# A change to a kernel

A Trainium2 kernel in raw Bass. Each change is traced through the code before it is run; then its result is given, and at the end why.

## The inputs

From the reference program:

~~~python
D_MODEL = 1024
BATCH = 1
SEQ = 512
DEPTH = 2
CHUNK = 64
Q_BLOCK = 128
EPS = 1e-6
NEG_INF = -1e30
MLA_HEADS = 8
QK_NOPE = 64
QK_ROPE = 32
V_HEAD = 64
Q_LORA = 256
KV_LORA = 128
ROPE_THETA = 10000.0
MLA_WIDTH = MLA_HEADS * V_HEAD
POOL_WINDOWS = (2, 4, 8, 16)
POOL_GROUPS = 4
POOL_GROUP_DIM = 64
POOL_WIDTH = POOL_GROUPS * POOL_GROUP_DIM
POOL_MAX_WIN = 16
SGU_BLOCK = 128
SGU_GROUPS = 4
SGU_GROUP_DIM = 64
SGU_WIDTH = SGU_GROUPS * SGU_GROUP_DIM
CONV_K = 3
CONV_WIDTH = 256
N_BRANCH = 4
D_FF = ((8 * D_MODEL + 3 * 256 - 1) // (3 * 256)) * 256
IN_SIZES = (Q_LORA, KV_LORA, QK_ROPE, POOL_WIDTH, SGU_WIDTH, SGU_WIDTH,
            CONV_WIDTH, CONV_WIDTH, CONV_WIDTH, N_BRANCH * D_MODEL)
IN_WIDTH = sum(IN_SIZES)
DEPTH_2 = 1
GRID_W = 64
CTX_LEN = 256
NA_HEADS = 8
NA_HEAD_DIM = 64
NA_WIN_ROWS = 8
NA_WIN_COLS = 16
GLA_HEADS = 4
GLA_DK = 64
GLA_DV = 128
GLA_GATE_RANK = 16
GLA_GATE_TAU = 16.0
GLA_LOG_ALPHA_MIN = -1.0
GLA_CHUNK = 64
N_MOD = 6
def setup_inputs(seed=0):
    out = dict(first_inputs(seed))
    for name, value in second_inputs(seed + 1).items():
        if name != "x":
            out[name + "_2"] = value
    return out
def setup_inputs(seed=0):
    import zlib
    import numpy as np
    out = dict(_drawn_inputs(seed))
    spreads = {}
    factors = {'g_cq': 7.263,
     'g_ckv': 4.575,
     'ctx_2': 5.787,
     'c_ctx_2': 3.493,
     'b_mod_2': 6.276,
     'norm1_g_2': 8.0,
     'norm2_g_2': 8.0,
     'na_q_norm_g_2': 8.0,
     'na_k_norm_g_2': 8.0,
     'na_rpb_2': 8.0,
     'gla_w_alpha_2': 6.223,
     'gla_b_alpha_2': 4.224,
     'gla_norm_g_2': 8.0,
     'w_branch_na_2': 2.981}
    for name, (base, spread) in spreads.items():
        noise = np.random.default_rng([zlib.crc32(name.encode()), seed]).standard_normal(out[name].shape)
        drawn = base * np.exp(spread * noise) if base else spread * noise
        out[name] = __import__('jax').numpy.asarray(drawn.astype(out[name].dtype))
    for name, factor in factors.items():
        out[name] = (out[name] * factor).astype(out[name].dtype)
    return out
~~~

## The kernel

This version passes the check below. Parts that the changes do not touch are left out, as marked.

~~~python
import numpy as np
import concourse.bass as bass
from concourse import mybir
from contextlib import ExitStack
F32 = mybir.dt.float32
F32R = mybir.dt.float32r
ALU = mybir.AluOpType
ACT = mybir.ActivationFunctionType
AXX = mybir.AxisListType.X
P, S, D, KT, TT = 128, 512, 1024, 8, 4
DEPTH, HEADS, FT, CTX = 2, 8, 22, 256
EPS = 1e-6
SCALE_MLA = (64 + 32) ** -0.5
BL = 140
B_CQ, B_KR, B_PIN, B_SU, B_SV, B_CVC, B_CVX, B_CVB = 0, (3, 5), (4, 6), 7, 9, 11, 13, 16
B_UQN, B_UQR, B_UKV, B_HEAD, B_BRA, B_OUT, B_FFN, B_DOWN = 15, 18, 19, 20, 52, 64, 72, 116
# ... lines 17 to 58 left out
S_GLA, S_NAQ, S_NAK, S_BA, S_WA, N_SECOND = 1426, 1427, 1428, 1429, 1433, 1433 + 512
M_SHIFT1, M_GATE1, M_SHIFT2, M_SHIFT1C = (0, 0), (0, 8), (0, 16), (0, 24)
M_SCALE1, M_SCALE2, M_GATE2, M_SCALE1C = (1, 0), (1, 8), (1, 16), (1, 24)
G_PRE_MIX, G_CQ, G_CKV, POOL_SCALE, G_SGU, CONV_W, G_POST_MIX, G_PRE_FFN, G_POST_FFN = 0, 8, 10, 11, 13, 15, 21, 29, 37
W_POOL, W_SGU, B_SGU, N_PARAM = 45, 45 + 256, 45 + 256 + 512, 45 + 256 + 512 + 256
C_IDENT, C_ONES, C_ROPE, C_INV, C_WIN, C_EPS, C_MASKQ, C_MASKK, N_CONST = 0, 128, 256, 768, 800, 802, 803, 931, 1059
class Count:
    def __init__(self, sem):
        self.sem, self.base, self.n, self.outer = sem, 0, 0, []
    def inc(self, ins):
        ins.then_inc(self.sem, 1)
        self.n += 1
    def value(self):
        return self.base + self.n
    def enter(self, reg, per):
        self.outer.append((self.base, self.n, per))
        self.base, self.n = self.base + self.n + per * reg, 0
    def leave(self, rounds):
        base, n, per = self.outer.pop()
        assert self.n == per, (self.sem, self.n, per)
        self.base, self.n = base, n + per * rounds
def build(nc, io):
    NB = io["weights"].shape[0]
    ctx = ExitStack()
    with ctx:
# ... lines 84 to 88 left out
        def keep(name, shape, dt=F32):
            t = at(name, shape, top[0], dt)
            top[0] += (nbytes(shape) + 63) // 64 * 64
            return t
        resid = keep("resid", [P, KT, S])
# ... lines 94 to 97 left out
        tmp = keep("tmp", [P, 4, S])
        params_at = top[0]
        params = keep("params", [P, N_PARAM])
        const = keep("const", [P, N_CONST])
        spread = keep("spread", [P, 8, P])
        root, rroot = keep("root", [P, 8]), keep("rroot", [P, 8])
        root_c, rroot_c = keep("root_c", [P, 8]), keep("rroot_c", [P, 8])
        ss_v, root_v, rroot_v = keep("ss_v", [P, 4]), keep("root_v", [P, 4]), keep("rroot_v", [P, 4])
        mx, negmax, rowsum, rinv = (keep(n, [P, 4]) for n in ("mx", "negmax", "rowsum", "rinv"))
# ... lines 107 to 112 stand in the diff
        root_q, rroot_q, q_scale = keep("root_q", [P, 32]), keep("rroot_q", [P, 32]), keep("q_scale", [P, 8, TT])
        q_scale_st = keep("q_scale_st", [P, 2, TT])
        root_o, rroot_o = keep("root_o", [P, 16]), keep("rroot_o", [P, 16])
        totals, decay = keep("totals", [P, 4, 8]), keep("decay", [P, 4, 8])
# ... lines 117 to 149 left out
        rows, rows_pos = region(phase)
        f_hi = at("f_hi", [P, FT, S], rows_pos[0], F32R)
        f_lo = at("f_lo", [P, FT, S], rows_pos[0] + FT * S * 4, F32R)
# ... lines 153 to 159 stand in the diff
        rstd_row, root_row = squares
        KB = 1024
        second_at = (nc.sbuf_usable_end - N_SECOND * 4) // 64 * 64
# ... lines 163 to 182 left out
        bias = lay("bias", [P, 2, 16, 64], 48)
# ... lines 184 to 197 left out
        ident, ones = const[:, C_IDENT:C_IDENT + P], const[:, C_ONES:C_ONES + P]
        rope = const[:, C_ROPE:C_ROPE + S]
        inv16 = const[:, C_INV:C_INV + 32].rearrange("p (c t) -> p c t", c=2)
        eps = const[:, C_EPS:C_EPS + 1]
# ... lines 202 to 204 left out
        def col(start, j):
            return params[:, start + j:start + j + 1]
        bank = [ctx.enter_context(nc.psum_tensor(f"bank{i}", [P, 512], F32)) for i in range(8)]
        def sem(name):
            return ctx.enter_context(nc.semaphore(name))
        const_loaded, params_loaded = sem("const_loaded"), sem("params_loaded")
        x_loaded = [sem(f"x_loaded{k}") for k in range(KT)]
        raw_loaded = [sem("raw_loaded0"), sem("raw_loaded1")]
# ... lines 213 to 220 stand in the diff
            "cq_ss", "cq_root", "cq_spread", "cq_bc", "cqn_t", "cqn_hi", "cqn_lo"))
        pooled_ready, sv_root, vn_ready, conv_ready, small_done, sgu_ready, br_hi_ready, br_lo_ready, q_rope_ready, \
            k_rope_ready = (sem(n) for n in (
                "pooled_ready", "sv_root", "vn_ready", "conv_ready", "small_done", "sgu_ready", "br_hi_ready",
                "br_lo_ready", "q_rope_ready", "k_rope_ready"))
        staged, scored, negmax_ready, prob_ready, prob_turned, prob_t_ready, pv_done, acc_ready = (sem(n) for n in (
            "staged", "scored", "negmax_ready", "prob_ready", "prob_turned", "prob_t_ready", "pv_done", "acc_ready"))
        turned, turn_hi, mrg_ready, mrg_hi_ready, mrg_lo_ready = (sem(n) for n in (
            "turned", "turn_hi", "mrg_ready", "mrg_hi_ready", "mrg_lo_ready"))
# ... lines 230 to 238 stand in the diff
        neg_ready, exp_ready, ln_ready, totals_ready, decay_ready, exps_ready, exp_step, exps_done, kend_ready, \
            qk_ready = (sem(n) for n in (
                "neg_ready", "exp_ready", "ln_ready", "totals_ready", "decay_ready", "exps_ready", "exp_step",
                "exps_done", "kend_ready", "qk_ready"))
        k_rope_2, q_rope_2, k_root, k_spread, q_root, o_root, o_spread, att_ready, y_t, y_hi_ready, y_lo_ready = (
            sem(n) for n in ("k_rope_2", "q_rope_2", "k_root", "k_spread", "q_root", "o_root", "o_spread", "att_ready",
                             "y_t", "y_hi_ready", "y_lo_ready"))
        bias_loaded = [sem("bias_loaded0"), sem("bias_loaded1")]
        na_staged, na_scored, na_negmax, na_prob_ready, na_turned, na_prob_t_ready, na_pv, bias_used = (
            sem(n) for n in ("na_staged", "na_scored", "na_negmax", "na_prob_ready", "na_turned", "na_prob_t_ready",
                             "na_pv", "bias_used"))
        k_squares = sem("k_squares")
# ... lines 251 to 263 left out
        def _(sp):
            weights = io["weights"]
            mods = io["mods"]
            def load(b, j):
                sp.wait_ge(blocks_split, b + 1)
                sp.dma_start(w_raw[:, j, :], weights[b]).then_inc(raw_loaded[j], 16)
            for k in range(KT):
                sp.dma_start(resid[:, k, :], io["x"][k]).then_inc(x_loaded[k], 16)
            with sp.Fori(0, DEPTH) as l:
# ... lines 273 to 284 stand in the diff
            with sp.Fori(B2 // 2, NB // 2) as i:
                for j in range(2):
                    load(2 * i + j, j)
            for b in range(NB // 2 * 2, NB):
                load(b, b % 2)
# ... lines 290 to 313 left out
        def _(pe):
# ... lines 315 to 324 left out
            def take(b):
                pe.wait_ge(blocks_split, b + 3)
# ... lines 327 to 341 stand in the diff
            def x_norm_sums(n, between=None):
                for k in range(KT):
                    x_norm_sum(n, k)
                    if between is not None:
                        between(k)
# ... lines 347 to 444 left out
            with pe.Fori(0, DEPTH) as l:
# ... lines 446 to 576 left out
                merging(l, BL * l + B_BRA, use, merge_1)
                w_out(l, BL * l + B_OUT, use, merge_1)
                y_norm_sums(2 * l)
                y_norm_spread(2 * l)
                ffn(BL * l + B_FFN, 16 * l + 8, lambda b: use("ffn", b, 0, l), lambda b: use("down", b, 0, l), FT * l,
                    norm=2 * l + 1)
                def mod_sums(j0, n):
# ... lines 584 to 596 stand in the diff
            def part(ins):
                ins.then_inc(part_done, 1)
            def context(name_c, slot, lo=False):
# ... lines 600 to 853 left out
            w_out(DEPTH, B2_OUT, use_2, merge_2, B2_OUT % 2)
            x_norm_sums(2 * DEPTH + 1)
            ffn(B2_FFN, 16 * DEPTH + 8, lambda b: use_2("ffn", b, 0, 0), lambda b: use_2("down", b, 0, 0), FT * DEPTH,
                B2_FFN % 2)
        @block.scalar
        def _(act):
            run = nc.scalar.activation
# ... lines 861 to 875 stand in the diff
                    act.wait_ge(x_summed, 8 * n + k + 1)
                    run(squares[k % 2], resid[:, k, :], ACT.Square).then_inc(x_sq, 1)
            def x_norm(n):
                act.wait_ge(x_summed, 8 * n + 8 + 2)
                run(root_row, bank[7][:, :], ACT.Sqrt, bias=eps, scale=1.0 / D).then_inc(x_root, 1)
            def apply_hi(l):
                for k in range(KT):
                    act.wait_ge(t_ready, 8 * l + k + 1)
                    run(act_hi[:, k, :], tmp[:, k % 4, :], ACT.Copy).then_inc(hi_ready, 1)
            def ffn(b0, ordinal, f0):
                with act.Fori(0, FT // 2) as i:
                    for j in range(2):
# ... lines 888 to 890 left out
                        run(f_hi[:, 2 * i + j, :], tmp[:, 2 + j, :], ACT.Copy).then_inc(f_hi_ready, 1)
            def ffn_scaled(b0, ordinal, f0):
                with act.Fori(0, FT // 2) as i:
                    for j in range(2):
# ... lines 895 to 897 left out
                        run(f_hi[:, 2 * i + j, :], tmp[:, 2 + j, :], ACT.Copy).then_inc(f_hi_ready, 1)
            def merging(l, b_bra, which, at):
                at_hi, _, gates, _, m_hi, _, _ = at
                for f in range(4):
                    act.wait_ge(turned, 4 * l + f + 1)
                    run(at_hi[:, f, :], bank[f][:, :], ACT.Copy).then_inc(turn_hi, 1)
                with act.Fori(0, 2) as i:
                    for pr in range(2):
# ... lines 906 to 910 left out
                        for j in range(2):
                            m = 4 * i + 2 * pr + j
# ... lines 913 to 918 stand in the diff
            run(cs[:, :, :], cs[:, :, :], ACT.Silu).then_inc(cs_ready, 1)
            x_squares(0, lambda k: act.wait_ge(x_ready, k + 1))
            x_norm(0)
            with act.Fori(0, DEPTH) as l:
                act.wait_ge(x_ready, 16 * l + 8)
                act.dma_start(params[:, :], io["params"][l]).then_inc(params_loaded, 16)
                apply_hi(l)
                for u in range(3):
                    act.wait_ge(blocks_done, BL * l + B_CQ + u + 1)
                    run(cq_raw[:, u, :], bank[u][:, :], ACT.Copy)
                    run(tmp[:, u, :], bank[u][:, :], ACT.Square).then_inc(bank_free[u], 1)
                for u in (4, 5):
                    act.wait_ge(blocks_done, BL * l + B_PIN[u - 4] + 1)
                    run(pin[:, u - 4, 16:], bank[u % 4][:, :], ACT.Copy).then_inc(bank_free[u % 4], 1)
                act.wait_ge(cq_ss, l + 1)
                run(root_c[:, 0:4], bank[7][:, 0:4], ACT.Sqrt, bias=eps, scale=1.0 / 256)
                run(root_c[:, 4:8], bank[7][:, 4:8], ACT.Sqrt, bias=eps, scale=1.0 / 128).then_inc(cq_root, 1)
                for u in (6, 7):
                    act.wait_ge(blocks_done, BL * l + B_SU + u - 5)
                    run(s_u[:, u - 6, :], bank[u % 4][:, :], ACT.Copy).then_inc(bank_free[u % 4], 1)
                act.wait_ge(blocks_done, BL * l + B_SV + 2)
                for tt in range(TT):
                    run(cv_b[:, tt // 2, tt % 2 * 256:tt % 2 * 256 + 256], bank[tt][:, 0:256], ACT.Square, accum_out=ss_v[:, tt:tt + 1])
                    run(s_v[:, tt, :], bank[tt][:, 0:256], ACT.Copy).then_inc(bank_free[tt], 1)
                for u in range(8, 12):
                    evacuated(u, l)
                run(root_v[:, :], ss_v[:, :], ACT.Sqrt, bias=eps, scale=1.0 / 256).then_inc(sv_root, 1)
                for j in range(3):
                    act.wait_ge(cqn_t, 3 * l + j + 1)
                    run(br_hi[:, j, :], cq_raw[:, j, :], ACT.Copy).then_inc(cqn_hi, 1)
                for u in (12, 13):
                    act.wait_ge(blocks_done, BL * l + B_CVC + u - 11)
                    run(cv_c[:, u % 2, :], bank[u % 4][:, :], ACT.Copy).then_inc(bank_free[u % 4], 1)
                act.wait_ge(blocks_done, BL * l + B_UQN + 1)
                for m in range(4):
                    u = 16 + m
                    run(q_nope[:, m, :], bank[u % 4][:, :], ACT.Copy).then_inc(bank_free[u % 4], 1)
                for u in (20, 21):
                    act.wait_ge(blocks_done, BL * l + B_CVB + u - 19)
                    run(cv_b[:, u % 2, :], bank[u % 4][:, :], ACT.Copy).then_inc(bank_free[u % 4], 1)
                for m in range(4):
                    u = K_NOPE_USE[m]
                    act.wait_ge(k_nope_done, 4 * l + m + 1)
                    run(k_nope[:, m, :], bank[u % 4][:, :], ACT.Copy).then_inc(bank_free[u % 4], 1)
                act.wait_ge(blocks_done, BL * l + B_UKV + 1)
# ... lines 964 to 967 left out
                for j in range(2):
                    act.wait_ge(conv_ready, 2 * l + j + 1)
                    run(br_hi[:, 4 + j, :], tmp[:, j, :], ACT.Copy).then_inc(br_hi_ready, 1)
                for c in range(2):
# ... lines 972 to 976 left out
                    run(br_hi[:, c, :], tmp[:, 2 + c, :], ACT.Copy).then_inc(br_hi_ready, 1)
                for c in range(2):
                    act.wait_ge(sgu_ready, 4 * l + 2 * c + 2)
                    run(br_hi[:, 2 + c, :], s_u[:, c, :], ACT.Copy).then_inc(br_hi_ready, 1)
                with act.Fori(0, HEADS // 2) as i:
                    for s in range(2):
# ... lines 983 to 991 left out
                        for qt in range(TT):
                            keys, at_p = (qt + 1) * P, qt * (qt + 1) // 2 * P
                            act.wait_ge(negmax_ready, 4 * h + qt + 1)
                            run(prob[:, at_p:at_p + keys], bank[4 + qt][:, 0:keys], ACT.Exp,
                                bias=negmax[:, qt:qt + 1], scale=SCALE_MLA,
# ... lines 997 to 999 left out
                        for kt, at_t in ((1, 512), (2, 896)):
                            act.wait_ge(prob_turned, 4 * h + kt + 1)
                            run(prob_t[:, at_t:at_t + (TT - kt) * P], bank[4 + kt][:, 0:(TT - kt) * P],
# ... lines 1003 to 1009 stand in the diff
                    act.wait_ge(x_summed, 8 * (2 * l + 1) + k + 1)
# ... lines 1011 to 1018 stand in the diff
                run(dst, bank[BANK_OF[name]][part, at_col:at_col + cols], func, **kw).then_inc(bank_free[BANK_OF[name]], 1)
            act.wait_ge(ctx_loaded, 16)
            run(ctx_sq[:, :, :], ctx_raw[:, :, :], ACT.Square).then_inc(ctx_squared, 1)
            act.wait_ge(ctx_ss, 1)
            run(root_row_c[:, :], bank[6][:, 0:CTX], ACT.Sqrt, bias=eps, scale=1.0 / D).then_inc(ctx_root, 1)
            def apply_hi_mod(n, shift):
                for k in range(KT):
                    act.wait_ge(t_ready, 8 * (DEPTH + n) + k + 1)
                    run(act_hi[:, k, :], tmp[:, k % 4, :], ACT.Identity, bias=mod(shift, k)).then_inc(hi_ready, 1)
            apply_hi_mod(0, M_SHIFT1)
            for k in range(KT):
                act.wait_ge(ctx_t, k + 1)
                run(hc_hi[:, k, :], ctx_n[:, k, :], ACT.Identity, bias=mod(M_SHIFT1C, k)).then_inc(ctx_hi, 1)
# ... lines 1032 to 1041 left out
            for j in range(2):
                ready(act, f"zc{j}")
                run(la[:, 2 * j, S:S + CTX], bank[BANK_OF[f"zc{j}"]][:, 0:CTX], ACT.Identity, bias=sec(S_BA + 2 * j))
                out_of(f"zc{j}", la[:, 2 * j + 1, S:S + CTX], ACT.Identity, cols=CTX, at_col=CTX,
                       bias=sec(S_BA + 2 * j + 1))
# ... lines 1047 to 1049 left out
            run(la[:, :, :], la[:, :, :], ACT.Ln, bias=ones[:, 0:1]).then_inc(ln_ready, 1)
# ... lines 1051 to 1118 left out
            with act.Fori(0, 2) as i:
                for pr in range(2):
                    b0 = B2_NA + 6 * i + 3 * pr
                    for s in range(2):
# ... lines 1123 to 1130 left out
                        def turned_out(qt):
# ... lines 1132 to 1135 left out
                            run(na_prob_t[:, qt % 2, 4:6, :].rearrange("p t k -> p (t k)"),
                                bank[5 + 2 * (qt % 2)][:, 0:CTX], ACT.Copy).then_inc(na_prob_t_ready, 1)
# ... lines 1138 to 1155 left out
            x_squares(2 * DEPTH + 1, lambda k: act.wait_ge(bank_free[k % 4], use_2("out", k % 4, k // 4, 0) + 2))
            x_norm(2 * DEPTH + 1)
            apply_hi_mod(1, M_SHIFT2)
            ffn(B2_FFN, lambda b: use_2("ffn", b, 0, 0), FT * DEPTH)
            for k in range(KT):
                act.wait_ge(bank_free[k % 4], use_2("down", k % 4, k // 4, 0) + 2)
                act.dma_start(io["out"][k], resid[:, k, :]).then_inc(stored, 16)
            act.wait_ge(stored, 16 * KT)
# ... lines 1164 to 1193 stand in the diff
                step.inc(v.reciprocal(rstd_row, root_row))
# ... lines 1195 to 1201 stand in the diff
                        .then_inc(lo_ready, 1)
# ... lines 1203 to 1209 stand in the diff
                low(KT - 1)
            def add_rows(gains, x0, then=None):
                def scaled(k):
                    if k >= 4:
                        dve.wait_ge(x_ready, x0 + k - 3)
                    step.inc(v.scalar_tensor_tensor(tmp[:, k % 4, :], y[:, k, :], col(gains, k), bank[6][:, :],
# ... lines 1216 to 1218 left out
                for k in range(KT):
                    following = scaled(k + 1) if k < KT - 1 else None
                    dve.wait_ge(step.sem, there)
                    v.tensor_tensor(resid[:, k, :], resid[:, k, :], tmp[:, k % 4, :], ALU.add).then_inc(x_ready, 1)
# ... lines 1223 to 1227 left out
            def ffn_scaled(rstd_there, b0, ordinal, f0):
                with dve.Fori(0, FT // 2) as i:
                    for j in range(2):
                        dve.wait_ge(blocks_done, b0 + 4 * i + 2 * j + 1)
                        dve.wait_ge(f_lo_ready, f0 + 2 * i + j + 1)
                        dve.wait_ge(step.sem, rstd_there)
# ... lines 1234 to 1255 left out
            def merging(l, b_bra, which, at):
                at_hi, at_lo, gates, sums, m_hi, m_lo, _ = at
# ... lines 1258 to 1261 left out
                with dve.Fori(0, 2) as i:
                    for pr in range(2):
                        b0 = b_bra + 6 * i + 3 * pr
                        for j in range(2):
# ... lines 1266 to 1273 left out
                            v.tensor_tensor(tmp[:, 2 + j, :], sums[:, m, :], tmp[:, j, :], ALU.add)\
                                .then_inc(mrg_ready, 1)
                        for j in range(2):
                            m = 4 * i + 2 * pr + j
# ... lines 1278 to 1308 stand in the diff
            for j in range(2):
                v.memset(negmax[:, j:j + 1], 0.0).then_inc(f_lo_ready, 1)
                v.memset(rinv[:, j:j + 1], 0.0).then_inc(mrg_lo_ready, 1)
            for k in range(KT):
                dve.wait_ge(x_loaded[k], 16)
                v.memset(credit[:, 20 + k:21 + k], 0.0).then_inc(x_ready, 1)
            dve.wait_ge(x_ready, 8)
            dve.wait_ge(cs_ready, 1)
            x_norm(0)
            with dve.Fori(0, DEPTH) as l:
                step.enter(l, PER_LAYER)
# ... lines 1320 to 1327 stand in the diff
                dve.wait_ge(blocks_done, BL * l + B_KR[1] + 1)
                v.tensor_tensor(rope_scr[0:32, 0, :], bank[3][0:32, :], rope[0:32, :], ALU.mult)
# ... lines 1330 to 1332 left out
                for s in range(2):
                    last = v.tensor_tensor(k_st[64:96, s, :], rope_scr[0:32, 0, :], rope_scr[0:32, 1, :], ALU.add)
# ... lines 1335 to 1337 left out
                v.tensor_copy(spread[:, :, :], rroot_c[:, :].unsqueeze(2).to_broadcast([P, 8, P])).then_inc(cq_spread, 1)
# ... lines 1339 to 1416 left out
                with dve.Fori(0, HEADS // 2) as i:
# ... lines 1418 to 1421 left out
                    for s in range(2):
                        h = 8 * l + 2 * i + s
                        b0 = BL * l + B_HEAD + 8 * i + 4 * s
                        half = slice(64 * s, 64 * s + 64)
# ... lines 1426 to 1466 left out
                y_norm(2 * l)
                def rows_low(k):
                    dve.wait_ge(hi_ready, 8 * (2 * l + 1) + k + 1)
                    v.scalar_tensor_tensor(act_lo[:, k, :], resid[:, k, :], col(G_PRE_FFN, k),
                                           act_hi[:, k, :].bitcast(F32), ALU.mult, ALU.subtract).then_inc(lo_ready, 1)
                add_rows(G_POST_MIX, 16 * l + 8, rows_low)
# ... lines 1473 to 1479 stand in the diff
                add_rows(G_POST_FFN, 16 * l + 16)
                x_norm(2 * l + 2)
                dve.wait_ge(mods_done, l + 1)
                v.tensor_copy(mod_sb[:, l, :], bank[5][:, 0:32]).then_inc(mod_ready, 1)
                step.leave(DEPTH)
            def out_of(name, dst, other, op=ALU.mult):
                v.tensor_tensor(dst, bank[BANK_OF[name]][:, :], other, op).then_inc(bank_free[BANK_OF[name]], 1)
            dve.wait_ge(x_ready, 16 * DEPTH + 8)
            dve.wait_ge(mod_ready, DEPTH)
# ... lines 1489 to 1494 left out
            def apply_mod(a, gain, shift):
                def low(k):
                    dve.wait_ge(hi_ready, 8 * a + k + 1)
                    v.scalar_tensor_tensor(act_lo[:, k, :], tmp[:, k % 4, :], mod(shift, k),
                                           act_hi[:, k, :].bitcast(F32), ALU.add, ALU.subtract).then_inc(lo_ready, 1)
# ... lines 1500 to 1513 left out
            for k in range(KT):
                dve.wait_ge(ctx_hi, k + 1)
                v.scalar_tensor_tensor(hc_lo[:, k, :], ctx_n[:, k, :], mod(M_SHIFT1C, k),
                                       hc_hi[:, k, :].bitcast(F32), ALU.add, ALU.subtract).then_inc(ctx_lo, 1)
# ... lines 1518 to 1586 left out
            for p in range(2):
                if p == 1:
                    ready(dve, "o1")
                for d in range(2):
# ... lines 1591 to 1596 left out
                    for n in order:
                        half = n % 2
                        name = f"u{half}_{c}"
                        ready(dve, name)
                        to = n + 1 if d == 0 else n - 1
                        ins = v.scalar_tensor_tensor(
# ... lines 1603 to 1646 left out
            for h in range(4):
                dve.wait_ge(y_hi_ready, h + 1)
                ins = v.tensor_tensor(y_lo[:, h, :], o_gla[:, h, :], y_hi[:, h, :].bitcast(F32), ALU.subtract)
# ... lines 1650 to 1652 left out
            with dve.Fori(0, 2) as i:
                step.enter(i, NA_STEPS)
                for pr in range(2):
# ... lines 1656 to 1661 left out
                    for s in range(2):
# ... lines 1663 to 1666 left out
                        for qt in range(TT):
                            prob, scale = na_prob[:, qt % 2, :], q_scale_st[:, s, qt:qt + 1]
                            dve.wait_ge(na_scored, 4 * h + qt + 1)
                            dve.wait_ge(na_turned, 4 * h + qt + 1)
                            ins = v.scalar_tensor_tensor(
# ... lines 1672 to 1674 left out
                            if qt == 3:
                                ins.then_inc(bias_used, 1)
# ... lines 1677 to 1699 left out
            def add_gated(b0, per, group, stage):
                for m in range(KT):
                    dve.wait_ge(blocks_done, b0 + per * (m + 1))
                    v.scalar_tensor_tensor(resid[:, m, :], bank[m % 4][:, :], mod(group, m), resid[:, m, :],
                                           ALU.mult, ALU.add).then_inc(bank_free[m % 4], 1)
                for b in range(4):
                    dve.wait_ge(bank_free[b], use_2(stage, b, 0, 0) + 3)
            add_gated(B2_OUT, 1, M_GATE1, "out")
            x_norm(2 * DEPTH + 1)
# ... lines 1709 to 1716 stand in the diff
    return w.reshape(k // P, P, m // P, P).transpose(2, 1, 0, 3).reshape(m // P, P, k)
def k_blocks(w):
    k, c = w.shape
    n = 1024 // c
    return w.reshape(k // P // n, n, P, c).transpose(0, 2, 1, 3).reshape(-1, P, 1024)
def tiles(ts):
    ts = list(ts) + [np.zeros((P, P), np.float32)] * (-len(ts) % 8)
# ... lines 1724 to 1757 left out
def second_blocks(a):
# ... lines 1759 to 1765 left out
    ga, gb = m_blocks(m_a), m_blocks(m_b)
# ... lines 1767 to 1769 left out
        out += [ga[m:m + 2], tiles([tile_of(a["w_branch_na_2"][0], k, m + j) for j in range(2) for k in range(4)])]
    out.append(m_blocks(a["w_out_2"][0]))
# ... lines 1772 to 1777 stand in the diff
    freqs = np.float32(10000.0) ** (-np.arange(16, dtype=np.float32) / np.float32(16))
    for half, pos in ((0, t // 64), (1, t % 64)):
        ang = (pos.astype(np.float32)[:, None] * freqs).T
        cos, sin = np.cos(ang), np.sin(ang)
        for r in (32 * half, 64 + 32 * half):
# ... lines 1783 to 1785 left out
    same = j // 64 == i // 64
# ... lines 1787 to 1794 left out
    order = mod_order()
# ... lines 1796 to 1812 left out
def columns(g):
    return g.reshape(-1, P).T
# ... lines 1815 to 1842 left out
def kernel(**inputs):
# ... lines 1844 to 1846 left out
    arrays = {
        "x": a["x"][0].T.reshape(KT, P, S),
        "weights": np.concatenate([b for l in range(DEPTH) for b in layer_blocks(a, l)] + second_blocks(a)),
        "params": np.stack([layer_params(a, l) for l in range(DEPTH)]),
# ... lines 1851 to 1858 stand in the diff
    }
    arrays = {k: np.ascontiguousarray(v) for k, v in arrays.items()}
    assert arrays["weights"].shape[0] == B2 + N_EARLY + 100
    nc = bacc.Bacc("TRN2", target_bir_lowering=False, num_devices=1)
    io = {k: nc.dram_tensor(k, v.shape, F32, kind="ExternalInput").ap() for k, v in arrays.items()}
    io["out"] = nc.dram_tensor("out", (KT, P, S), F32, kind="ExternalOutput").ap()
    build(nc, io)
    r = run_bass_kernel_spmd(nc, [arrays], core_ids=[0])
    return np.ascontiguousarray(r.results[0]["out"].reshape(D, S).T)[None]
~~~

## The check

Each version is built for the chip and then run in the instruction-level simulator with its race detector on. The run must end, and the outputs must be finite and agree with the reference within bounds. A version can fail by a data race, a semaphore race, a deadlock, NaN or inf, wrong values, a read of memory that it has not written, or a refusal by the build. The simulator fills memory that was never written with NaN and refuses most reads of bytes that still belong to an earlier tile.

## Change 1, to the kernel above

~~~diff
--- before.py
+++ after.py
@@ -107,6 +107,8 @@
         credit = keep("credit", [P, 32])
         one = keep("one", [P, 8])
         cs = keep("cs", [P, 2, 8])
+        g_pre = keep("g_pre", [P, 8])
+        pick = keep("pick", [P, 8])
         mod_sb = keep("mod_sb", [P, DEPTH, 32])
         gain1, gain1_c, gain2 = keep("gain1", [P, 8]), keep("gain1_c", [P, 8]), keep("gain2", [P, 8])
         root_k, rroot_k = keep("root_k", [P, 48]), keep("rroot_k", [P, 48])
@@ -153,7 +155,7 @@
         y = at("y", [P, KT, S], act_hi_at)
         mod_acc = at("mod_acc", [P, 32, P], act_lo_at)
         high, _ = region(rows_pos[0] + 2 * FT * S * 4)
-        mod_raw = high("mod_raw", [P, 2, 1024])
+        mod_raw = high("mod_raw", [P, 4, 1024])
         root_row_c, rstd_row_c = rows("root_row_c", [P, CTX]), rows("rstd_row_c", [P, CTX])
         squares = [spread[:, 4 * j:4 * j + 4, :].rearrange("p j c -> p (j c)") for j in range(2)]
         sum_sq = tmp[:, 2, :]
@@ -213,8 +215,8 @@
         hi_split, blocks_split, blocks_done = sem("hi_split"), sem("blocks_split"), sem("blocks_done")
         bank_free = [sem(f"bank_free{b}") for b in range(8)]
         x_ready = sem("x_ready")
-        y_sq, y_sum, ss_done, root_done, spread_done, bc_done = (sem(n) for n in (
-            "y_sq", "y_sum", "ss_done", "root_done", "spread_done", "bc_done"))
+        y_sq, y_sum, root_done, spread_done, bc_done = (sem(n) for n in (
+            "y_sq", "y_sum", "root_done", "spread_done", "bc_done"))
         x_sq, x_summed, x_root = sem("x_sq"), sem("x_summed"), sem("x_root")
         t_ready, hi_ready, lo_ready = sem("t_ready"), sem("hi_ready"), sem("lo_ready")
         cq_ss, cq_root, cq_spread, cq_bc, cqn_t, cqn_hi, cqn_lo = (sem(n) for n in (
@@ -230,9 +232,10 @@
         silu_done, f_ready, f_hi_ready, f_lo_ready = (sem(n) for n in ("silu_done", "f_ready", "f_hi_ready", "f_lo_ready"))
         q_rope_done = sem("q_rope_done")
         k_nope_done, dve_step, stored = sem("k_nope_done"), sem("dve_step"), sem("stored")
-        cs_loaded, cs_ready, mod_used, mod_summed, mods_done, mod_ready = (sem(n) for n in (
-            "cs_loaded", "cs_ready", "mod_used", "mod_summed", "mods_done", "mod_ready"))
-        mod_loaded = [sem("mod_loaded0"), sem("mod_loaded1")]
+        cs_loaded, cs_ready, mod_used, mods_done, mod_ready = (sem(n) for n in (
+            "cs_loaded", "cs_ready", "mod_used", "mods_done", "mod_ready"))
+        mod_loaded = [sem(f"mod_loaded{j}") for j in range(4)]
+        g_pre_loaded, ident_placed = sem("g_pre_loaded"), sem("ident_placed")
         ctx_loaded, second_loaded, part_done = sem("ctx_loaded"), sem("second_loaded"), sem("part_done")
         swap_loaded = sem("swap_loaded")
         ctx_squared, ctx_ss, ctx_root, ctx_t, ctx_hi, ctx_lo = (sem(n) for n in ("ctx_squared", "ctx_ss", "ctx_root", "ctx_t", "ctx_hi", "ctx_lo"))
@@ -273,12 +276,13 @@
                 with sp.Fori(0, B_DOWN // 2) as i:
                     for j in range(2):
                         load(BL * l + 2 * i + j, j)
-                with sp.Fori(0, (BL - B_DOWN) // 2) as i:
-                    for j in range(2):
-                        load(BL * l + B_DOWN + 2 * i + j, j)
-                        n = 24 * l + 2 * i + j
+                with sp.Fori(0, (BL - B_DOWN) // 4) as i:
+                    for j in range(4):
+                        load(BL * l + B_DOWN + 4 * i + j, j % 2)
+                        n = 24 * l + 4 * i + j
                         sp.wait_ge(mod_used, n + 1)
                         sp.dma_start(mod_raw[:, j, :], mods[n]).then_inc(mod_loaded[j], 16)
+            sp.wait_ge(mod_used, 24 * DEPTH + 4)
             sp.dma_start(ctx_raw[:, :, :], io["ctx"]).then_inc(ctx_loaded, 16)
             sp.dma_start(second[:, :], io["second"]).then_inc(second_loaded, 16)
             sp.dma_start(swap, io["swap"]).then_inc(swap_loaded, 16)
@@ -327,15 +331,19 @@
             def free(b, n):
                 pe.wait_ge(bank_free[b], n + 1)
             def y_norm_sums(n):
-                pe.wait_ge(y_sum, 8 * n + 8 + 2)
+                nc.tensor.transpose(bank[7][:, P:2 * P], ident, ident).then_inc(ident_placed, 1)
+                pe.wait_ge(y_sum, 8 * n + 7 + 2)
                 for tt in range(TT):
-                    last = mm(bank[7][:, tt:tt + 1], sum_sq[:, tt * P:tt * P + P], ones[:, 0:1], start=True, stop=True)
-                last.then_inc(ss_done, 1)
+                    mm(bank[7][:, 0:4], sum_sq[:, tt * P:tt * P + P], pick[:, 3 - tt:7 - tt], start=(tt == 0),
+                       stop=False)
+                pe.wait_ge(y_sq, 8 * n + 8)
+                for tt in range(TT):
+                    last = mm(bank[7][:, 0:4], squares[1][:, tt * P:tt * P + P], pick[:, 3 - tt:7 - tt], start=False,
+                              stop=(tt == TT - 1))
+                last.then_inc(y_sum, 1)
             def y_norm_spread(n):
                 pe.wait_ge(spread_done, n + 1)
-                for tt in range(TT):
-                    last = mm(bank[6][:, tt * P:tt * P + P], spread[:, tt, :], ident, start=True, stop=True)
-                last.then_inc(bc_done, 1)
+                mm(bank[6][:, :], ones, squares[0], start=True, stop=True).then_inc(bc_done, 1)
             def x_norm_sum(n, k):
                 pe.wait_ge(x_sq, 8 * n + k + 1)
                 mm(bank[7][:, :], ones, squares[k % 2], start=(k == 0), stop=(k == KT - 1)).then_inc(x_summed, 1)
@@ -584,13 +592,13 @@
                     for j in range(j0, j0 + n):
                         last = mm(bank[5][:, j:j + 1], mod_acc[:, j, :], ones[:, 0:1], start=True, stop=True)
                     return last
-                pe.wait_ge(mod_summed, 32 * l + 32)
-                mod_sums(0, 4)
+                pe.wait_ge(mod_used, 24 * l + 24 + 4)
                 y_norm_sums(2 * l + 1)
-                mod_sums(4, 4)
+                mod_sums(0, 7)
                 y_norm_spread(2 * l + 1)
-                x_norm_sums(2 * l + 2, lambda k: mod_sums(8 + k, 1) if k < KT - 1 else None)
-                mod_sums(15, 17).then_inc(mods_done, 1)
+                mod_sums(7, 7)
+                x_norm_sums(2 * l + 2, lambda k: mod_sums(14 + 2 * k, 2) if k < KT - 1 else None)
+                mod_sums(28, 4).then_inc(mods_done, 1)
             def take_bank(name):
                 free(BANK_OF[name], USE_OF[name])
                 return bank[BANK_OF[name]]
@@ -861,15 +869,16 @@
             def evacuated(u, l):
                 act.wait_ge(bank_free[u % 4], use("early", u % 4, u // 4, l) + 2)
             def rows_out(n, b0, per):
-                with act.Fori(0, 2) as i:
-                    for m in range(4):
-                        act.wait_ge(blocks_done, b0 + per * (4 * i + m + 1))
-                        act.wait_ge(y_sum, 8 * n + 4 * i + m + 1)
-                        run(squares[m % 2], bank[m][:, :], ACT.Square).then_inc(y_sq, 1)
-                        run(y[:, 4 * i + m, :], bank[m][:, :], ACT.Copy).then_inc(bank_free[m], 1)
-            def y_norm(n):
-                act.wait_ge(ss_done, n + 1)
-                run(root[:, 0:4], bank[7][:, 0:4], ACT.Sqrt, bias=eps, scale=1.0 / D).then_inc(root_done, 1)
+                run(root[:, 4:5], ones[:, 0:1], ACT.Sqrt)
+                for t in range(KT):
+                    m = t % 4
+                    act.wait_ge(blocks_done, b0 + per * (t + 1))
+                    act.wait_ge(y_sum, 8 * n + t + 1)
+                    run(squares[m % 2], bank[m][:, :], ACT.Square).then_inc(y_sq, 1)
+                    if t == KT - 1:
+                        act.wait_ge(y_sum, 8 * n + 8 + 2)
+                        run(root[:, 0:4], bank[7][:, 0:4], ACT.Sqrt, bias=eps, scale=1.0 / D).then_inc(root_done, 1)
+                    run(y[:, t, :], bank[m][:, :], ACT.Copy).then_inc(bank_free[m], 1)
             def x_squares(n, updated):
                 for k in range(KT):
                     updated(k)
@@ -913,6 +922,7 @@
                             act.wait_ge(mrg_ready, 8 * l + m + 1)
                             run(m_hi[:, m, :], tmp[:, 2 + j, :], ACT.Copy).then_inc(mrg_hi_ready, 1)
             act.dma_start(const[:, :], io["const"]).then_inc(const_loaded, 16)
+            act.dma_start(g_pre[:, :], io["g_pre"][0]).then_inc(g_pre_loaded, 16)
             act.dma_start(cs[:, :, :], io["cs"]).then_inc(cs_loaded, 16)
             act.wait_ge(const_loaded, 16)
             act.wait_ge(cs_loaded, 16)
@@ -1003,7 +1013,6 @@
                                 ACT.Copy).then_inc(prob_t_ready, 1)
                 merging(l, BL * l + B_BRA, use, merge_1)
                 rows_out(2 * l, BL * l + B_OUT, 1)
-                y_norm(2 * l)
                 for k in range(KT):
                     act.wait_ge(x_ready, 16 * l + 8 + k + 1)
                     run(act_hi[:, k, :], resid[:, k, :], ACT.Copy, scale=col(G_PRE_FFN, k)).then_inc(hi_ready, 1)
@@ -1011,8 +1020,8 @@
                     run(squares[k % 2], resid[:, k, :], ACT.Square).then_inc(x_sq, 1)
                 x_norm(2 * l + 1)
                 ffn_scaled(BL * l + B_FFN, lambda b: use("ffn", b, 0, l), FT * l)
+                act.dma_start(g_pre[:, :], io["g_pre"][l + 1]).then_inc(g_pre_loaded, 16)
                 rows_out(2 * l + 1, BL * l + B_DOWN, 3)
-                y_norm(2 * l + 1)
                 x_squares(2 * l + 2, lambda k: act.wait_ge(x_ready, 16 * l + 16 + k + 1))
                 x_norm(2 * l + 2)
             def out_of(name, dst, func=ACT.Copy, cols=S, part=slice(0, P), at_col=0, **kw):
@@ -1164,30 +1173,29 @@
         @block.vector
         def _(dve):
             step = Count(dve_step)
+            mod_there = [0, 0]
             v = nc.vector
             def did(ins):
                 step.inc(ins)
                 dve.wait_ge(step.sem, step.value())
             def y_squares(n, each=None):
-                step.inc(v.memset(sum_sq, 0.0))
-                cleared = step.value()
-                with dve.Fori(0, 2) as i:
+                for t in range(KT):
                     if each is not None:
-                        step.enter(i, MOD_STEPS)
-                    for m in range(4):
-                        if each is not None:
-                            each(i, m)
-                        dve.wait_ge(step.sem, cleared)
-                        dve.wait_ge(y_sq, 8 * n + 4 * i + m + 1)
-                        dve.wait_ge(y_sum, 8 * n + 4 * i + m + 2)
-                        v.tensor_tensor(sum_sq, sum_sq, squares[m % 2], ALU.add).then_inc(y_sum, 1)
-                    if each is not None:
-                        step.leave(2)
+                        each(t)
+                    if t == KT - 1:
+                        break
+                    dve.wait_ge(y_sq, 8 * n + t + 1)
+                    if t == 0:
+                        v.tensor_copy(sum_sq, squares[0]).then_inc(y_sum, 1)
+                    else:
+                        dve.wait_ge(y_sum, 8 * n + t + 2)
+                        v.tensor_tensor(sum_sq, sum_sq, squares[t % 2], ALU.add).then_inc(y_sum, 1)
             def y_norm(n):
                 dve.wait_ge(root_done, n + 1)
                 did(v.reciprocal(rroot[:, 0:4], root[:, 0:4]))
-                v.tensor_copy(spread[:, 0:4, :], rroot[:, 0:4].unsqueeze(2).to_broadcast([P, 4, P]))\
-                    .then_inc(spread_done, 1)
+                dve.wait_ge(ident_placed, n + 1)
+                v.tensor_tensor(spread[:, 0:4, :], bank[7][:, P:2 * P].unsqueeze(1).to_broadcast([P, 4, P]),
+                                rroot[:, 0:4].unsqueeze(2).to_broadcast([P, 4, P]), ALU.mult).then_inc(spread_done, 1)
                 dve.wait_ge(bc_done, n + 1)
             def x_norm_later(n):
                 dve.wait_ge(x_root, n + 1)
@@ -1195,7 +1203,7 @@
                 return step.value()
             def x_norm(n):
                 dve.wait_ge(step.sem, x_norm_later(n))
-            def apply(a, gains):
+            def apply(a):
                 def low(k):
                     dve.wait_ge(hi_ready, 8 * a + k + 1)
                     v.tensor_tensor(act_lo[:, k, :], tmp[:, k % 4, :], act_hi[:, k, :].bitcast(F32), ALU.subtract)\
@@ -1203,7 +1211,7 @@
                 for k in range(KT):
                     if k >= 4:
                         dve.wait_ge(lo_ready, 8 * a + k - 3)
-                    v.scalar_tensor_tensor(tmp[:, k % 4, :], resid[:, k, :], col(gains, k), rstd_row,
+                    v.scalar_tensor_tensor(tmp[:, k % 4, :], resid[:, k, :], g_pre[:, k:k + 1], rstd_row,
                                            ALU.mult, ALU.mult).then_inc(t_ready, 1)
                     if k >= 1:
                         low(k - 1)
@@ -1278,31 +1286,38 @@
                             dve.wait_ge(mrg_hi_ready, 8 * l + m + 1)
                             v.tensor_tensor(m_lo[:, m, :], tmp[:, 2 + j, :], m_hi[:, m, :].bitcast(F32),
                                             ALU.subtract).then_inc(mrg_lo_ready, 1)
-            def modulation(l, i, m):
-                prod = tmp[:, 0:2, :].rearrange("p a (b c) -> p (a b) c", c=P)
-                summed = 32 * l + 16 * i + 4 * m
-                for g in range(3):
-                    n, j = 24 * l + 12 * i + 3 * m + g, (3 * m + g) % 2
-                    raw = mod_raw[:, j, :].rearrange("p (k c) -> p k c", k=KT)
-                    dve.wait_ge(mod_loaded[j], 192 * l + 96 * i + 16 * ((3 * m + g) // 2) + 16)
-                    for who in range(2 if g == 0 else 1):
-                        ins = v.tensor_tensor(prod, raw, cs[:, who, :].unsqueeze(2).to_broadcast([P, KT, P]), ALU.mult)
-                        if g == 0 and who == 0:
-                            did(ins)
-                        else:
-                            ins.then_inc(mod_used, 1)
-                            dve.wait_ge(mod_used, n + 3)
-                        to = 8 * g + 4 * i + m if who == 0 else 24 + 4 * i + m
-                        v.tensor_reduce(mod_acc[:, to, :], prod.rearrange("p k c -> p c k"), AXX, ALU.add)\
-                            .then_inc(mod_summed, 1)
-                        dve.wait_ge(mod_summed, summed + (who + 1 if g == 0 else g + 2))
+            def modulation(l, t):
+                for u in range(3 * t, 3 * t + 3):
+                    n, j, chunk = 24 * l + u, u % 4, u // 4
+                    half, g = chunk // 3, chunk % 3
+                    dve.wait_ge(mod_loaded[j], 96 * l + 16 * (u // 4) + 16)
+                    for k in (2 * j, 2 * j + 1):
+                        raw = mod_raw[:, j, k % 2 * 512:k % 2 * 512 + 512]
+                        for who in ((1, 0) if g == 0 else (0,)):
+                            sums, to = bank[4 + who][:, :], (8 * g if who == 0 else 24) + 4 * half
+                            if k > 0:
+                                dve.wait_ge(step.sem, mod_there[who])
+                            if k == 7:
+                                sums = mod_acc[:, to:to + 4, :].rearrange("p j c -> p (j c)")
+                            if k == 0:
+                                ins = v.tensor_scalar(sums, raw, cs[:, who, k:k + 1], None, ALU.mult)
+                            else:
+                                ins = v.scalar_tensor_tensor(sums, raw, cs[:, who, k:k + 1], bank[4 + who][:, :],
+                                                             ALU.mult, ALU.add)
+                            step.inc(ins)
+                            mod_there[who] = step.value()
+                    dve.wait_ge(step.sem, mod_there[0])
+                    v.memset(credit[:, 8:9], 0.0).then_inc(mod_used, 1)
+            did(v.memset(pick[:, :], 0.0))
+            did(v.memset(pick[:, 3:4], 1.0))
             for b in range(8):
                 v.memset(credit[:, b:b + 1], 0.0).then_inc(bank_free[b], 1)
             v.memset(mx[:, :], 0.0).then_inc(acc_ready, 1)
+            for j in range(4):
+                v.memset(credit[:, 28 + j:29 + j], 0.0).then_inc(mod_used, 1)
             for j in range(2):
                 v.memset(credit[:, 16 + j:17 + j], 0.0).then_inc(y_sum, 1)
                 v.memset(credit[:, 18 + j:19 + j], 0.0).then_inc(x_summed, 1)
-                v.memset(credit[:, 8 + j:9 + j], 0.0).then_inc(mod_used, 1)
                 v.memset(credit[:, 10 + j:11 + j], 0.0).then_inc(na_turned, 1)
                 v.memset(credit[:, 12 + j:13 + j], 0.0).then_inc(na_prob_t_ready, 1)
                 v.memset(credit[:, 14 + j:15 + j], 0.0).then_inc(na_pv, 1)
@@ -1320,8 +1335,9 @@
                 dve.wait_ge(x_ready, 16 * l + 8)
                 def evacuated(u):
                     dve.wait_ge(bank_free[u % 4], use("early", u % 4, u // 4, l) + 2)
+                dve.wait_ge(g_pre_loaded, 16 * l + 16)
+                apply(2 * l)
                 dve.wait_ge(params_loaded, 16 * l + 16)
-                apply(2 * l, G_PRE_MIX)
                 did(v.memset(w_sgu[64:128, :, 0:64], 0.0))
                 v.memset(pin[:, :, 0:16], 0.0)
                 did(v.memset(cv_z[:, :, 0:2], 0.0))
@@ -1473,7 +1489,7 @@
                 rstd_there = x_norm_later(2 * l + 1)
                 ffn_scaled(rstd_there, BL * l + B_FFN, lambda b: use("ffn", b, 0, l), FT * l)
                 dve.wait_ge(f_lo_ready, FT * l + FT + 2)
-                y_squares(2 * l + 1, lambda i, m: modulation(l, i, m))
+                y_squares(2 * l + 1, lambda t: modulation(l, t))
                 for m in range(4):
                     dve.wait_ge(bank_free[m], use("down", m, 0, l) + 3)
                 y_norm(2 * l + 1)
@@ -1709,8 +1725,7 @@
             apply_mod(2 * DEPTH + 1, gain2, M_SHIFT2)
             ffn(B2_FFN, lambda b: use_2("ffn", b, 0, 0), FT * DEPTH)
             add_gated(B2_FFN + 2 * FT, 3, M_GATE2, "down")
-PER_LAYER = 103
-MOD_STEPS = 4
+PER_LAYER = 157
 NA_STEPS = 40
 def m_blocks(w):
     k, m = w.shape
@@ -1772,6 +1787,9 @@
     return out + ffn_blocks(a["w_ffn_gate_2"][0], a["w_ffn_up_2"][0], a["w_ffn_down_2"][0])
 def mod_order():
     return [8 * g + m for g in (0, 2, 3, 1, 4, 5) for m in range(8)]
+def mod_blocks(w):
+    tiles_ = w.reshape(KT, P, 48, P)[:, :, mod_order()].reshape(KT, P, 2, 3, 2, 512)
+    return tiles_.reshape(4, 2, P, 2, 3, 2, 512).transpose(3, 5, 4, 0, 2, 1, 6).reshape(48, P, 1024)
 def second_params(a):
     c = np.zeros((P, N_SECOND), np.float32)
     t = np.arange(S)
@@ -1851,8 +1869,8 @@
         "const": constants(),
         "ctx": a["ctx_2"][0].T.reshape(KT, P, CTX).transpose(1, 0, 2),
         "cs": np.stack([columns(a["c_2"][0]), columns(a["c_ctx_2"])], 1),
-        "mods": m_blocks(a["w_mod_2"][0])[[mod_order()[24 * l + 8 * g + m] for l in range(2) for m in range(8)
-                                           for g in range(3)]],
+        "mods": mod_blocks(a["w_mod_2"][0]),
+        "g_pre": np.stack([columns(g) for g in a["g_pre_mix"]] + [np.zeros((P, KT), np.float32)]),
         "second": second_params(a),
         "bias": bias_rows(a["na_rpb_2"][0]),
         "swap": np.eye(P, dtype=np.float32)[np.arange(P).reshape(4, 2, 16)[:, ::-1].reshape(-1)],
~~~

### Trace

1. The diff, hunk by hunk.
- `g_pre` and `pick` are kept in SBUF, 32 bytes each per partition.
- `mod_raw` grows from 2 to 4 slots of 4 KiB.
- `ss_done` and `mod_summed` go. `mod_loaded` becomes four semaphores. `g_pre_loaded` and `ident_placed` arrive.
- SP: the mod loop is 6 trips of 4, with a wait on `mod_used` before the `ctx_raw` load.
- PE: `y_norm_sums` accumulates with `pick` into bank 7 columns 0:4 and places the identity in columns 128:256. `y_norm_spread` is one matmul into bank 6. `mod_sums` is split differently.
- ACT: `rows_out` is unrolled and holds the Sqrt. `y_norm` is gone. Two kinds of `g_pre` loads are added.
- DVE: `y_squares`, `y_norm`, `apply` and `modulation` are rewritten, the last on banks 4 and 5. Credits change.
- `PER_LAYER` becomes 157, and `MOD_STEPS` goes.
- Host: `mod_blocks` and the `g_pre` array are added.

2. Space. The kept tiles add 128 bytes. `mod_raw` adds 8 KiB in `high`, whose limits and neighbours are in lines left out, so no total can be formed. Could its new half hit live data at load? The first four loads follow `load(BL * l + B_DOWN + ...)`, which waits for `blocks_split` deep in the FFN. Attention buffers are finished by then. Afterwards `ctx_raw`, `second` and `swap` follow `sp.wait_ge(mod_used, 24 * DEPTH + 4)` = 52, met only after all 48 units.

3. Slot protocol of `mod_raw`. SP waits `mod_used >= n + 1`. With 4 credits, n = 0..3 pass. n = 4 needs 5, one unit consumed, which is unit 0 of slot 0. n = 47 needs 48, so units 0..43 are consumed, and slot 3 was last held by unit 43. DVE waits `mod_loaded[j]` at `96 * l + 16 * (u // 4) + 16`: 16 first, 96 for u = 20, 112 for l = 1, u = 0. Six loads per slot per layer give 96. Two loads on one semaphore never fly together, since the second follows the consumption of the first.

4. Is the release in `modulation` early? Each unit ends with `dve.wait_ge(step.sem, mod_there[0])`. The order of `who` is (1, 0), so that value is the last step issued and covers both readers. The memset with the increment follows it.

5. Accumulation in PSUM. At k > 0 DVE waits `mod_there[who]` before rereading `bank[4 + who]`. At k = 0 it overwrites the bank; the preceding unit's last wait covers the k = 7 read. `scalar_tensor_tensor` has one PSUM tensor input and one SBUF input, as the Trainium skill's PSUM page requires (at most one tensor input from PSUM), and the output is fp32. Attention used these banks, but DVE has since waited on `blocks_done` of the FFN, which depends on all of it. PE writes bank 5 only after `mod_used` 24l + 28, and the next DVE use follows `mods_done`.

6. Does `mod_acc` overwrite a live `act_lo`? The first write is at u = 3, in t = 1, after DVE waited `y_sq >= 8n + 1`, which ACT raised after a down block. The gate and up matmuls reading `act_lo` are finished.

7. Data order. `mod_blocks` gives axes (l, half, g, j, P, kk, 512). Block 24l + 12·half + 4g + j matches `chunk = u // 4`, `half = chunk // 3`, `g = chunk % 3`. k = 2j + kk selects `k % 2 * 512`. The targets 8g + 4·half and 24 + 4·half fill all 32 tiles.

8. Step count. Two chunks with g = 0 take 16 steps each and four take 8: 64. The old 103 held 2 memsets of `sum_sq` and 2·4 modulation steps, leaving 93. 93 + 64 = 157, so the assertion in `leave` holds. The two `did` calls on `pick` come before `enter` and enter its base.

9. `y_sum`. It starts at 2. DVE adds 7 per n and PE adds 1. For n = 0, ACT at t = 2 waits for 3, the t = 0 copy of `squares[0]`. At t = 7 it waits for 8, the t = 5 add on `squares[1]`. PE waits for 9, all seven adds. Its last matmul raises 10, which ACT's Sqrt awaits. For n = 1, DVE at t = 1 waits for 11, which is 10 plus its own t = 0. Could the PE increment stand in for a DVE one? PE increments only after waiting for the seventh, and DVE starts the next round only after `root_done`.

10. Cycle check. At t = 7 ACT holds bank 3 until PE finishes. PE needs `y_sq` 8n + 8, already raised by that Square, and `mod_used`, which DVE raises in `each(7)` before the `break`. DVE's `bank_free` waits come later. Nothing waits back on ACT.

11. `pick[:, 3 - tt:7 - tt]` has its one at output column tt: for tt = 0 columns 3..6, for tt = 3 columns 0..3. Only tt = 0 of the first set starts, so 7 later matmuls add; the zero region is bank 7. PE's work in between touches no bank 7. The transpose comes before the start, and the PSUM page says bits and not data are cleared, so the identity survives.

12. Does the transpose, placed before the `y_sum` wait, meet a reader of bank 7? For n = 2l, PE has passed `w_out`, fed by merging after attention. For n = 2l + 1, `mod_used` follows DVE's `rstd_there`, which follows ACT's `x_root`. DVE reads the identity after `ident_placed` and `root_done`, so ACT's read of bank 7 is over. PE's next write there follows `spread_done`.

13. `spread[k, tt, c] = ident[k, c] * rroot[k, tt]`. With `ones` as stationary, column tt·128 + c of bank 6 is rroot[c, tt] on every partition, as before. `spread[:, 0:4]` is `squares[0]`, whose last reader was DVE's t = 6 add; PE may read only `squares[1]`, before root.

14. `sum_sq` is first written by `tensor_copy`, so the removed memset leaves no unwritten read. Its `tmp` slot was last read in merging before `mrg_lo_ready`, or in the FFN before `f_lo_ready`. ACT's next use of `squares` follows `x_ready`, itself after `bc_done`. `root[:, 4:5]` is scratch from the loaded `ones`.

15. `g_pre`. Loads bring 16, 32, 48. DVE waits 16 and 32. The reload on ACT follows `apply_hi`, whose `t_ready` waits cover the reads of `g_pre` in `apply`. Index l + 1 = 2 exists as zeros and is unread. The `params_loaded` wait now follows `apply`, which no longer reads `params`, and precedes the later uses.

16. `mod_sums` counts: 7, 7, seven pairs from 14 to 27, then 4: all 32. Its wait for mod data stands before the first.

17. Weighing. No fault follows from the printed lines. The riskiest new access is DVE's read of the identity in bank 7 beside the row sums, closed by `dve.wait_ge(root_done, n + 1)` and `dve.wait_ge(ident_placed, n + 1)`. What remains open is the unseen placement of the larger `mod_raw`. The forecast is a pass.

Verdict before the run: it passes the check (chance of passing: 82 in 100).

### Result

The version passed the check. It also gave the right result on a Trainium2 chip.

## Why change 1 passed

A near version failed with a data race:

~~~text
RaceCondition: Single-core race (core 0)
WRITE(ctx_raw_123) without proper synchronization with prior op WRITE(mod_raw_119) that updates mod_loaded2 to 192, but this WRITE only waited on mod_loaded2 >= 176. Both are SDMA packets (numbered per (queue, engine) ring, over the whole run, in the order their producers registered them): prior is packets on HWDGE queue of SP (qSPDynamicHW) engines 0,1,2,3,4,5,6,7,8,9,10,11,12,13,14,15 (#333 on engine 0); current is packets on HWDGE queue of SP (qSPDynamicHW) engines 0,1,2,3,4,5,6,7,8,9,10,11,12,13,14,15 (#336 on engine 0): same ring (engine 0), but no packet from #333 up to (not including) # [cut]
[cut]
~~~

From that version to this one:

~~~diff
--- before.py
+++ after.py
@@ -283,4 +283,5 @@
                         sp.wait_ge(mod_used, n + 1)
                         sp.dma_start(mod_raw[:, j, :], mods[n]).then_inc(mod_loaded[j], 16)
+            sp.wait_ge(mod_used, 24 * DEPTH + 4)
             sp.dma_start(ctx_raw[:, :, :], io["ctx"]).then_inc(ctx_loaded, 16)
             sp.dma_start(second[:, :], io["second"]).then_inc(second_loaded, 16)
~~~

The weak point is the reuse of `mod_raw` memory by the `ctx_raw` load. In the loop the last wait is `sp.wait_ge(mod_used, n + 1)` with n = 47, so 48. Four of those counts are credits, so 44 units are known to be consumed, and this wait does not show that the loads of units 44 to 47 have landed.

The added `sp.wait_ge(mod_used, 24 * DEPTH + 4)` asks for 52 = 4 + 48. DVE raises the count for a unit only after `dve.wait_ge(mod_loaded[j], ...)` and after its last read, so 52 means that every load has landed and been read.

The near version lacks only this line. Its message fits exactly: slot 2 gets 12 loads, unit 46 brings `mod_loaded2` to 192, and consumption of unit 42 proves only 176. The deciding rule is in the message and the Trainium skill's DMA page: on one queue a later DMA's write is not ordered after an earlier DMA's write, and a wait for the full completion count orders it. The overlap of the two tiles is shown by the message; their placement is in lines left out. Slot 2 lies beyond the old two-slot `mod_raw`, which is likely why the older kernel did not need the wait.

The trace in hindsight. The forecast was right. Step 2 decided it: it asked about the loads that follow the loop, quoted the new wait and computed 52, met after all 48 units. Step 3 supplied the other half, that the loop's own last wait covers only units 0 to 43. The two were not joined into the statement that loads could be in flight, and step 17 called a different access the riskiest, the identity read in bank 7. Step 2 left the placement of the larger `mod_raw` open because those lines are left out; the pass settles it for the build and the simulator, and the chip run gave the right result. Steps 12 and 14 also lean on attention and FFN lines that are partly left out.

To carry over. When a DMA ring gains slots and credits, subtract the credits from the loop's last wait to see which loads may, as far as that wait shows, still be in flight, and check that a later DMA into overlapping bytes waits for all of them, since the same queue does not order its write after theirs.
